# A change to a kernel

A Trainium2 kernel in raw Bass. Each change is traced through the code before it is run; then its result is given, and at the end why.

## The inputs

From the reference program:

~~~python
D_MODEL = 1024
BATCH = 1
SEQ = 512
DEPTH = 1
CHUNK = 64
N_META = 16
LN_EPS = 1e-5
RMS_EPS = 1e-6
HG_HEADS = 8
HG_DK = 128
HG_DV = D_MODEL // HG_HEADS
HG_K_WIDTH = HG_HEADS * HG_DK
HG_V_WIDTH = HG_HEADS * HG_DV
LRU_WIDTH = D_MODEL
LRU_BLOCKS = 8
LRU_BLOCK = LRU_WIDTH // LRU_BLOCKS
CONV_W = 4
LRU_C = 8.0
SPLIT_SIZES = (HG_K_WIDTH, HG_K_WIDTH, HG_V_WIDTH, HG_V_WIDTH, LRU_WIDTH, LRU_WIDTH, D_MODEL, D_MODEL)
IN_COLS = 2 * HG_K_WIDTH + 2 * HG_V_WIDTH + 2 * LRU_WIDTH + 2 * D_MODEL
N_EXPERTS = 64
TOP_K = 6
D_EXPERT = 256
D_SHARED = 256
ROUTED_SCALE = 2.5
EXPERT_BLOCK = 128
DEEPNORM_ALPHA = (2.0 * DEPTH) ** 0.25
DEEPNORM_BETA = (8.0 * DEPTH) ** -0.25
kernel_name = 'hybrid_hgrn2_rglru_moe_block'
~~~

The reference program's inputs, by name, type and shape:

~~~text
x: float32 [1, 512, 1024]
meta_tokens: float32 [16, 1024]
ln_in_g: float32 [1024]
ln_in_b: float32 [1024]
w_in: float32 [1, 1024, 8192]
b_in: float32 [1, 8192]
hg_lb_logits: float32 [2, 1024]
hg_norm_g: float32 [1, 128]
conv_w: float32 [1, 4, 1024]
conv_b: float32 [1, 1024]
lru_wa: float32 [1, 8, 128, 128]
lru_ba: float32 [1, 1024]
lru_wx: float32 [1, 8, 128, 128]
lru_bx: float32 [1, 1024]
lru_lambda: float32 [1, 1024]
w_out: float32 [1, 1024, 1024]
ln1_g: float32 [1, 1024]
ln1_b: float32 [1, 1024]
router_w: float32 [1, 1024, 64]
router_bias: float32 [1, 64]
we_gate: float32 [1, 64, 1024, 256]
we_up: float32 [1, 64, 1024, 256]
we_down: float32 [1, 64, 256, 1024]
ws_gate: float32 [1, 1024, 256]
ws_up: float32 [1, 1024, 256]
ws_down: float32 [1, 256, 1024]
ln2_g: float32 [1, 1024]
ln2_b: float32 [1, 1024]
~~~

## The kernel

This version passes the check below. Parts that the changes do not touch are left out, as marked.

~~~python
from contextlib import ExitStack
import numpy as np
import concourse.bass as bass
from concourse import mybir
P = 128
D = 1024
KB = D // P
META = 16
T = 512
TA = META + T
TT = T // P
HEADS = 8
GROUPS = 8
GQ, GF, GV, GO, GX, GL, GHG, GLRU = range(8)
PAIRS = GROUPS // 2
PARTS = 4
W_ORDER = (GF, GV, GQ, GX, GO, GL, GHG, GLRU)
EARLY = 2
CHUNK = 64
# ... lines 20 to 29 left out
QUAD = 4
QUADS_MAX = ITEMS // QUAD
CHUNK_W = 2048
CHUNKS = 3
PAIR = 2
RING = CHUNKS * QUAD
TAB = 5
MERGED_CHUNK = 4
FAR = 4096.0
ALPHA = 2.0 ** 0.25
LN_EPS, RMS_EPS = 1e-5, 1e-6
# ... lines 41 to 52 left out
class Steps:
    def __init__(self, eng, sem, base=0):
        self.eng, self.sem, self.base, self.n = eng, sem, base, 0
    def __call__(self, ins):
        self.n += 1
        ins.then_inc(self.sem, 1)
        self.eng.wait_ge(self.sem, self.base + self.n)
    def add(self, ins):
        self.n += 1
        ins.then_inc(self.sem, 1)
    def sync(self):
        self.eng.wait_ge(self.sem, self.base + self.n)
def program(nc, a, out, stop=9, dbg=None):
    with ExitStack() as whole:
        sems = {}
        def sem(name):
            if name not in sems:
                sems[name] = whole.enter_context(nc.semaphore(name))
            return sems[name]
        top = [(nc.sbuf_base + 63) // 64 * 64]
        def sb(name, shape, dt=F32, at=None):
            size = int(np.prod(shape[1:])) * (2 if dt == BF16 else 4)
            if at is None:
                at = top[0]
                top[0] += (size + 63) // 64 * 64
                assert top[0] <= nc.sbuf_usable_end, (name, top[0])
            return nc.alloc_sbuf_tensor_at(name, shape, dt, offset=at)
        pair = [whole.enter_context(nc.psum_tensor(f"pair{i}", [P, 1024], F32)) for i in range(4)]
        banks = [pair[i // 2][:, (i % 2) * 512:(i % 2) * 512 + 512] for i in range(8)]
        mem = {}
        mem["ident"] = sb("ident", [P, P])
        mem["ones"] = sb("ones", [P, P])
        mem["acc"] = sb("acc", [P, TT, D])
        raw_at = top[0]
# ... lines 87 to 95 left out
        mem["h1_rows"] = nc.dram_tensor("h1_rows", (T, D), F32, kind="Internal").ap()
        mem["w_raw"] = sb("w_raw", [P, PAIRS, 2, D])
        after_w = top[0]
        front(nc, a, sem, sb, banks, mem, stop, dbg, top, raw_at, ring_end, phase, after_w)
        if stop <= 2:
            return
        top[0] = after_w
        out_and_route(nc, a, sem, sb, banks, pair, mem, stop, dbg, top, phase)
        if stop <= 3:
            return
        top[0] = phase
        experts(nc, a, sem, sb, banks, pair, mem, stop, dbg)
        if stop <= 4:
            dump(nc, sem, dbg, mem["acc"][:, :, :])
            return
        top[0] = phase
        output_norm(nc, a, sem, sb, mem, out)
def project_out(pe, mem, banks, t, n, j):
    return pe.matmul(banks[2 * (t % 2) + n][:, :], mem["merged"][:, j, t * P:(t + 1) * P],
                     mem["w_raw"][:, j // 2, j % 2, n * 512:(n + 1) * 512], start=(j == 0), stop=(j == HEADS - 1))
def front(nc, a, sem, sb, banks, mem, stop, dbg, top, raw_at, ring_end, phase, after_w):
    ident, ones, acc, merged, w_raw = (mem[n] for n in ("ident", "ones", "acc", "merged", "w_raw"))
    low, low_end = [raw_at], raw_at + MERGED_CHUNK * CHUNK_W * 4
    def sb_low(name, shape):
        at = low[0]
        low[0] += int(np.prod(shape[1:])) * 4
        assert low[0] <= low_end
        return sb(name, shape, at=at)
    top[0] = raw_at + (MERGED_CHUNK + 2) * CHUNK_W * 4
    hT = [sb(f"hT{n}", [P, KB, TA], F32R) for n in range(2)]
    par = [sb(f"par{s}", [P, NCOL]) for s in range(2)]
    lw = [sb(f"lw{s}", [P, 2, P]) for s in range(2)]
    cols = sb("cols", [P, 2, KB])
    cmask = sb("cmask", [P, CHUNK])
    mid, mid_end = [top[0]], phase
    def sb_mid(name, shape):
        at = mid[0]
        mid[0] += (int(np.prod(shape[1:])) * 4 + 63) // 64 * 64
        assert mid[0] <= mid_end, (name, mid, mid_end)
        return sb(name, shape, at=at)
    assert top[0] <= ring_end
# ... lines 137 to 144 stand in the diff
    def load_pair(sp, j, m):
        sp.dma_start(w_raw[:, m], a["w_in"][j, :, m]).then_inc(sem(f"w_here_{m}"), 16)
    def split_hi(act, j, n):
# ... lines 148 to 259 stand in the diff
        b = sb_low("b", [P, TA])
        q = sb_low("q", [P, T])
        eq = sb_low("eq", [P, T])
# ... lines 263 to 269 stand in the diff
        vt = sb("vt", [P, TT, P])
        vm = sb_mid("vm", [META, P])
        sc = sb_low("sc", [P, TT, CHUNK])
        S = sb_low("S", [P, NCH, P])
        vT = sb("vT", [P, TA])
        o2 = vT[:, 0:T]
        rms = sb("rms", [P, T])
        y = sb("y", [P, T])
        xr = sb_mid("xr", [P, CONV_W - 1 + TA])
        xc = sb_mid("xc", [P, TA])
        rr = sb_mid("rr", [P, TA])
        ii = sb_mid("ii", [P, TA])
        la = sb_mid("la", [P, TA])
        pp = sb_mid("pp", [P, TA])
        u = sb_mid("u", [P, TA])
# ... lines 285 to 291 stand in the diff
        split_at = (slice(0, TA // 2), slice(TA // 2, TA))
        wide = {GF: (BF_, BQ_), GV: (BV_, BX_), GX: (BX_, BF_)}
        halves = lambda t: t[:, :].rearrange("p (t h s) -> p t h s", t=TT, h=2)
        of_half = lambda bank: bank[:, 0:TT * CHUNK].rearrange("p (t s) -> p t s", t=TT)
        chunked = lambda t: t.rearrange("p (c s) -> p c s", c=NCH)
# ... lines 297 to 305 stand in the diff
                        sp.wait_ge(sem("w_lo_ready"), GROUPS * (j - 1) + 6 + 2 * m)
                        sp.wait_ge(sem("all_cols_here"), 16)
                    load_pair(sp, j, m)
                    if m == 0 and params:
                        load_params(sp, j, s)
            load_head(1, 1)
            with sp.Fori(1, HEADS // 2) as r:
# ... lines 313 to 320 stand in the diff
                for s in range(2):
                    j = 2 * r + s
                    def project(g, bank=None):
                        n = W_ORDER.index(g)
                        to = [(wide[g][i][:, 0:TA // 2], split_at[i]) for i in range(2)] if bank is None else \
# ... lines 326 to 331 stand in the diff
                                                     start=(k == 0 and m == 0), stop=(k == KB - 1 and m == 2))
                        return last
                    pe.wait_ge(sem("hg_taken"), j + 1)
                    pe.wait_ge(sem("l_taken"), j + 1)
                    project(GF).then_inc(pe_sem["f_done"], 1)
                    pe.wait_ge(sem("o_taken"), j + 1)
                    pe.wait_ge(sem("lru_taken"), j + 1)
                    project(GV).then_inc(pe_sem["v_done"], 1)
                    pe.wait_ge(sem("f_taken"), j + 1)
                    project(GQ, BQ_).then_inc(pe_sem["q_done"], 1)
                    pe.wait_ge(sem("v_taken"), j + 1)
                    pe.wait_ge(sem("ri_taken"), j + 1)
                    for t in range(TT):
                        pe.transpose(BV_[:, t * P:(t + 1) * P], vT[:, META + t * P:META + (t + 1) * P], ident[:])
                    pe.transpose(B7[0:META, 128:256], vT[:, 0:META], ident[:]).then_inc(pe_sem["vt_done"], 1)
                    project(GX).then_inc(pe_sem["x_done"], 1)
                    pe.wait_ge(sem("vt_taken"), j + 1)
                    project(GO, BV_).then_inc(pe_sem["o_done"], 1)
                    pe.wait_ge(sem("q_taken"), j + 1)
                    project(GL, BQ_).then_inc(pe_sem["l_done"], 1)
# ... lines 352 to 354 left out
                    pe.transpose(B7[0:META, 256:384], k_st[:, 0:META], ident[:]).then_inc(pe_sem["kt_done"], 1)
# ... lines 356 to 362 left out
                    last.then_inc(pe_sem["ri_done"], 1)
# ... lines 364 to 371 left out
                    last.then_inc(pe_sem["sc_done"], 1)
# ... lines 373 to 378 left out
                    last.then_inc(pe_sem["kv_done"], 1)
                    pe.wait_ge(sem("x_taken"), j + 1)
                    project(GHG, BF_).then_inc(pe_sem["hg_done"], 1)
# ... lines 382 to 391 left out
                    last.then_inc(pe_sem["out_done"], 1)
                    project(GLRU, BX_).then_inc(pe_sem["lru_done"], 1)
                    pe.wait_ge(sem("o2_ready"), j + 1)
                    pe.matmul(B5[:, 0:T], ones[:], o2, start=True, stop=True).then_inc(pe_sem["rms_done"], 1)
            for name in ("o_taken", "l_taken", "hg_taken", "lru_taken"):
                pe.wait_ge(sem(name), HEADS + 1)
            for j in range(HEADS):
                if j % 2 == 0:
                    pe.wait_ge(sem(f"w_here_{j // 2}"), 16 * (HEADS + 1))
                if j == HEADS - 1:
                    pe.wait_ge(sem("merged_done"), HEADS)
                for t in range(EARLY):
                    for n in range(2):
                        last = project_out(pe, mem, banks, t, n, j)
# ... lines 406 to 415 stand in the diff
                    c = lambda n: par[s][:, n:n + 1]
                    act.wait_ge(sem(f"par_here_{s}"), 16 * r + 16)
                    act.wait_ge(pe_sem["f_done"], j + 1)
                    for of, bank in zip(split_at, wide[GF]):
                        last = act.activation(sig_f[:, of], bank[:, 0:TA // 2], ACT.Sigmoid, bias=c(C_BF))
                    last.then_inc(sem("f_taken"), 1)
                    split_hi(act, j, 4)
                    act.wait_ge(sem("f_ready"), j + 1)
                    act.activation(u[:], f[:], ACT.Ln).then_inc(sem("lf_ready"), 1)
                    act.wait_ge(pe_sem["v_done"], j + 1)
                    for of, bank in zip(split_at, wide[GV]):
                        last = act.activation(vT[:, of], bank[:, 0:TA // 2], ACT.Identity, bias=c(C_BV))
                    last.then_inc(sem("v_taken"), 1)
                    split_hi(act, j, 5)
                    act.wait_ge(pe_sem["q_done"], j + 1)
                    act.activation(q_in[:], BQ_[:, 0:T], ACT.Sigmoid, bias=c(C_BQ)).then_inc(sem("sigq_ready"), 1)
                    split_hi(act, j, 6)
                    act.wait_ge(pe_sem["vt_done"], j + 1)
                    act.activation(vm[:], B7[0:META, 128:256], ACT.Copy)
                    act.activation(vt[:].rearrange("p t c -> p (t c)"), BV_[:, 0:T], ACT.Copy).then_inc(sem("vt_taken"), 1)
# ... lines 436 to 444 left out
                    act.wait_ge(pe_sem["x_done"], j + 1)
# ... lines 446 to 449 left out
                    act.wait_ge(pe_sem["o_done"], j + 1)
                    act.activation(sg[0][:], BV_[:, 0:T], ACT.Sigmoid, bias=c(C_BG)).then_inc(sem("sigo_ready"), 1)
                    split_hi(act, j + 1, 0)
                    act.wait_ge(pe_sem["l_done"], j + 1)
                    act.activation(gx[:], BQ_[:, 0:T], ACT.Identity, bias=c(C_BL)).then_inc(sem("l_taken"), 1)
                    act.wait_ge(pe_sem["kt_done"], j + 1)
                    act.activation(kTm[:], B7[0:META, 256:384], ACT.Copy)
                    act.activation(kT[:].rearrange("p t c -> p (t c)"), B4[:, 0:T], ACT.Copy).then_inc(sem("kt_taken"), 1)
                    split_hi(act, j + 1, 1)
                    act.wait_ge(pe_sem["ri_done"], j + 1)
                    act.activation(rr[:, 0:META], B7[:, 32:48], ACT.Sigmoid, bias=c(C_BA))
                    act.activation(rr[:, META:TA], B5[:, 0:T], ACT.Sigmoid, bias=c(C_BA))
                    act.activation(ii[:, 0:META], B7[:, 48:64], ACT.Sigmoid, bias=c(C_BI))
                    act.activation(ii[:, META:TA], B6[:, 0:T], ACT.Sigmoid, bias=c(C_BI)).then_inc(sem("ri_taken"), 1)
                    act.wait_ge(sem("ri_taken"), j + 2)
                    act.wait_ge(sem("gelu_arg"), j + 1)
                    act.activation(gt[:], gt[:], ACT.Sigmoid, scale=GELU_B).then_inc(sem("gelu_sig"), 1)
                    act.activation(la[:], rr[:], ACT.Exp, scale=own[s][:, 2:3])
                    act.activation(pp[:], rr[:], ACT.Tanh, scale=own[s][:, 3:4]).then_inc(sem("a_ready"), 1)
                    act.wait_ge(pe_sem["hg_done"], j + 1)
                    act.activation(sg[1][:], BF_[:, 0:T], ACT.Sigmoid, bias=c(C_BHG)).then_inc(sem("hg_taken"), 1)
                    split_hi(act, j + 1, 2)
                    act.wait_ge(pe_sem["out_done"], j + 1)
                    act.activation(halves(o2)[:, :, 0], of_half(B4), ACT.Square)
                    act.activation(halves(o2)[:, :, 1], of_half(B6), ACT.Square).then_inc(sem("o2_ready"), 1)
                    act.wait_ge(pe_sem["lru_done"], j + 1)
                    act.activation(sg[2][:], BX_[:, 0:T], ACT.Sigmoid, bias=c(C_BLRU)).then_inc(sem("lru_taken"), 1)
                    split_hi(act, j + 1, 3)
                    act.wait_ge(sem("u2_ready"), j + 1)
                    act.activation(pp[:], pp[:], ACT.Sqrt, scale=2.0).then_inc(sem("u_root"), 1)
                    act.wait_ge(pe_sem["rms_done"], j + 1)
                    act.activation(rms[:], B5[:, 0:T], ACT.Sqrt, bias=eps[:], scale=1.0 / P).then_inc(sem("rms_ready"), 1)
        @block.vector
# ... lines 483 to 488 stand in the diff
            v.wait_ge(sem("all_cols_here"), 16)
            st0(v.tensor_scalar(lam[:, 5], all_cols[:, 0], -1.0, None, ALU.mult))
            st0.add(v.tensor_scalar(lam[:, 2], lam[:, 5], 0.0, None, ALU.max))
# ... lines 492 to 497 stand in the diff
            st0(v.tensor_scalar(t_, e_, 2.0, None, ALU.add))
            st0(v.reciprocal(t_, t_))
            st0(v.tensor_tensor(t_, t_, e_, ALU.mult))
            st0(v.tensor_tensor(s2, t_, t_, ALU.mult))
            st0(v.tensor_scalar(ac, s2, 2.0 / 15, 2.0 / 13, ALU.mult, ALU.add))
            for n in (11, 9, 7, 5, 3, 1):
                st0(v.tensor_tensor(ac, ac, s2, ALU.mult))
                st0(v.tensor_scalar(ac, ac, 2.0 / n, None, ALU.add))
            st0(v.tensor_tensor(ac, ac, t_, ALU.mult))
# ... lines 507 to 515 stand in the diff
                    st = Steps(v, sem("dve2_step"), N * j + st0.n)
                    c = lambda n: par[s][:, n:n + 1]
                    v.wait_ge(sem(f"par_here_{s}"), 16 * r + 16)
                    st(v.tensor_copy(own[s][:], derived[:, bass.ds(j, 1)].rearrange("p a n -> p (a n)")))
                    v.wait_ge(sem("f_taken"), j + 1)
                    st(v.tensor_scalar(f[:], sig_f[:], own[s][:, 1:2], own[s][:, 0:1], ALU.mult, ALU.add))
                    v.tensor_scalar(kk[:], f[:], -1.0, 1.0, ALU.mult, ALU.add).then_inc(sem("f_ready"), 1)
                    v.wait_ge(sem("lf_ready"), j + 1)
                    st(v.tensor_tensor_scan(b[:], reset[:], u[:], 0.0, ALU.mult, ALU.add))
                    b4 = b[:, META:TA].rearrange("p (c i s) -> p c i s", c=NCH, i=NSUB)
                    mid = b4[:, :, :, SUB // 2 - 1:SUB // 2]
                    bc = chunked(b[:, META:TA])
                    st.add(v.tensor_tensor(chunked(k_st[:, META:TA]), bc[:, :, CHUNK - 1:CHUNK].broadcast_to([P, NCH, CHUNK]),
                                           bc, ALU.subtract))
                    v.tensor_tensor(k_st[:, 0:META], b[:, META - 1:META].broadcast_to([P, META]), b[:, 0:META],
                                    ALU.subtract).then_inc(sem("kst_arg"), 1)
                    for i in range(NSUB):
                        n = SUB * (i + 1)
                        st.add(v.tensor_tensor(k_in[:, i, :, 0:n], mid[:, :, i].broadcast_to([P, NCH, n]),
                                               bc[:, :, 0:n], ALU.subtract))
                    v.tensor_tensor(eq[:].rearrange("p (c i s) -> p (c i) s", c=NCH, i=NSUB),
                                    b4.rearrange("p c i s -> p (c i) s"),
                                    mid.rearrange("p c i s -> p (c i) s").broadcast_to([P, NCH * NSUB, SUB]),
                                    ALU.subtract).then_inc(sem("args_ready"), 1)
# ... lines 540 to 569 left out
                    v.wait_ge(pe_sem["sc_done"], j + 1)
# ... lines 571 to 573 left out
                    v.wait_ge(pe_sem["kv_done"], j + 1)
# ... lines 575 to 586 left out
                    st(v.reciprocal(u[:], u[:]))
# ... lines 588 to 593 left out
                    st(v.tensor_tensor(gx[:], gx[:], pp[:, META:TA], ALU.mult))
                    v.wait_ge(sem("lru_taken"), j + 2)
                    st(v.tensor_tensor(gx[:], gx[:], sg[2][:], ALU.mult))
                    v.wait_ge(sem("rms_ready"), j + 1)
                    st(v.reciprocal(y[:], rms[:]))
                    for h, bank in enumerate((B4, B6)):
                        st(v.scalar_tensor_tensor(halves(y)[:, :, h], of_half(bank), c(C_NG), halves(y)[:, :, h],
                                                  ALU.mult, ALU.mult))
                    v.wait_ge(sem("o_taken"), j + 2)
# ... lines 603 to 619 stand in the diff
                for n in range(PARTS):
                    split_lo(pool, j + 1, n)
    if stop <= 2:
        dump(nc, sem, dbg, merged[:, :, :])
def load_chunk(sp, a, raw, sem, slot, expert, c):
    src = a["w_gate_up"][expert, :, c] if c < 2 else a["w_down"][expert]
# ... lines 626 to 628 left out
def out_and_route(nc, a, sem, sb, banks, pair, mem, stop, dbg, top, phase):
    ident, ones, acc, merged, raw = (mem[n] for n in ("ident", "ones", "acc", "merged", "raw"))
    h1_rows = mem["h1_rows"]
    g1 = sb("g1", [P, D])
    b1 = sb("b1", [P, D])
    h1T = sb("h1T", [P, KB, T])
    rw = sb("rw", [P, KB, E])
    rbias = sb("rbias", [P, E])
    ws_gu = sb("ws_gu", [P, KB, 2 * F])
    ws_dn = sb("ws_dn", [P, 2, D])
    stats = sb("stats1", [P, TT, 2, 6])
    mv = sb("mv1", [P, TT, 2])
    rs = sb("rs1", [P, TT, 2])
    before = sb("before", [P, P])
# ... lines 643 to 649 left out
    with nc.Block() as block:
        @block.sync
        def _(sp):
            sp.dma_start(g1[:], a["norm_rows"][2:3].broadcast_to([P, D])).then_inc(sem("ln1_here"), 16)
            sp.dma_start(b1[:], a["norm_rows"][3:4].broadcast_to([P, D])).then_inc(sem("ln1_here"), 16)
            for t, n in ((rw, "router_w"), (rbias, "router_bias"), (before, "before"), (before2, "before2"),
                         (steps64, "steps64"), (steps4, "steps4"), (e_col, "e_col"), (iota, "iota"),
                         (onehot, "onehot"), (tok, "tok")):
                src = a[n].broadcast_to([P, E]) if n == "router_bias" else a[n]
                sp.dma_start(t[:], src).then_inc(sem("route_here"), 16)
            sp.dma_start(ws_gu[:], a["ws_gate_up"]).then_inc(sem("shared_here"), 16)
            sp.dma_start(ws_dn[:], a["ws_down"]).then_inc(sem("shared_here"), 16)
            for t in range(TT):
                for c in range(CHUNKS):
                    if ring_slot(t, c) not in (MERGED_CHUNK, MERGED_CHUNK + 1):
                        load_chunk(sp, a, raw, sem, ring_slot(t, c), t, c)
            for t in range(TT):
                sp.wait_ge(sem("h1_ready"), t + 1)
                sp.dma_start(h1_rows[t * P:(t + 1) * P], acc[:, t]).then_inc(sem("h1_stored"), 16)
        @block.tensor
        def _(pe):
            for t in range(EARLY, TT):
                pe.wait_ge(sem("mix_taken"), t - 1)
                for n in range(2):
                    for j in range(HEADS):
                        last = project_out(pe, mem, banks, t, n, j)
                last.then_inc(sem("mix_done"), 1)
            for t in range(TT):
                pe.wait_ge(sem("h1_ready"), t + 1)
                if t >= 2:
                    pe.wait_ge(sem("h1T_taken"), t - 1)
                for k in range(KB):
                    last = pe.transpose(pair[2 + t % 2][:, k * P:(k + 1) * P], acc[:, t, k::KB], ident[:])
                last.then_inc(sem("h1T_done"), 1)
        @block.vector
        def _(v):
            st = Steps(v, sem("ln1_step"))
            def normed(t):
                v.wait_ge(sem("std1_ready"), t + 1)
                st(v.reciprocal(rs[:, t, 0:1], rs[:, t, 1:2]))
                st(v.tensor_scalar(acc[:, t], acc[:, t], mv[:, t, 0:1], rs[:, t, 0:1], ALU.subtract, ALU.mult))
                st(v.tensor_tensor(acc[:, t], acc[:, t], g1[:], ALU.mult))
                v.tensor_tensor(acc[:, t], acc[:, t], b1[:], ALU.add).then_inc(sem("h1_ready"), 1)
            def mixed(t):
                v.wait_ge(sem("mix_done"), t + 1)
                v.scalar_tensor_tensor(acc[:, t], acc[:, t], ALPHA, pair[t % 2][:, :], ALU.mult, ALU.add)\
                 .then_inc(sem("mix_taken"), 1)
                v.wait_ge(sem("mix_taken"), t + 1)
                st.add(v.bn_stats(stats[:, t, 0], acc[:, t, 0:512]))
                st(v.bn_stats(stats[:, t, 1], acc[:, t, 512:1024]))
                st(v.bn_aggr(mv[:, t], stats[:, t]))
                v.tensor_scalar(rs[:, t, 0:1], mv[:, t, 1:2], LN_EPS, None, ALU.add).then_inc(sem("var1_ready"), 1)
            for t in range(EARLY):
                mixed(t)
            v.wait_ge(sem("ln1_here"), 32)
            for t in range(TT):
                normed(t)
                if t + EARLY < TT:
                    mixed(t + EARLY)
        @block.scalar
        def _(act):
            def root(t):
                act.wait_ge(sem("var1_ready"), t + 1)
                act.activation(rs[:, t, 1:2], rs[:, t, 0:1], ACT.Sqrt).then_inc(sem("std1_ready"), 1)
            for t in range(EARLY):
                root(t)
            for t in range(TT):
                if t + EARLY < TT:
                    root(t + EARLY)
                act.wait_ge(sem("h1T_done"), t + 1)
                act.activation(h1T[:, :, t * P:(t + 1) * P], pair[2 + t % 2][:, :].rearrange("p (k c) -> p k c", k=KB),
                               ACT.Copy).then_inc(sem("h1T_taken"), 1)
    top[0] = phase
# ... lines 723 to 731 left out
    norm = sb("norm", [P, TT, 2])
# ... lines 733 to 742 left out
    with nc.Block() as block:
        R, PO, W_, SM = banks[0], banks[1], banks[6], banks[7]
        @block.sync
        def _(sp):
            for n in (MERGED_CHUNK, MERGED_CHUNK + 1):
                load_chunk(sp, a, raw, sem, n, n // CHUNKS, n % CHUNKS)
        @block.tensor
        def _(pe):
# ... lines 751 to 801 left out
        def _(act):
            act.wait_ge(sem("logits_done"), 1)
            act.activation(sc[:].rearrange("p t e -> p (t e)"), R[:, 0:TT * E], ACT.Sigmoid).then_inc(sem("scores_ready"), 1)
            for j in range(2):
                act.wait_ge(sem("shared_up_done"), j + 1)
                act.activation(aT[:, j], banks[2 + j][:, :], ACT.Silu).then_inc(sem("silu_ready"), 1)
            act.wait_ge(sem("pwT_done"), 1)
            act.activation(pwT[:].rearrange("p t c -> p (t c)"), PO[:, :], ACT.Copy).then_inc(sem("pwT_ready"), 1)
        @block.vector
        def _(v):
            st = Steps(v, sem("route_step"))
# ... lines 813 to 843 left out
            for j in range(2):
                v.wait_ge(sem("silu_ready"), j + 1)
                v.wait_ge(sem("shared_up_done"), j + 3)
                v.tensor_tensor(aT[:, j], aT[:, j], banks[4 + j][:, :], ALU.mult).then_inc(sem("a_shared_ready"), 1)
# ... lines 848 to 881 left out
    if stop <= 3:
        dump(nc, sem, dbg, acc[:, :, :])
def experts(nc, a, sem, sb, banks, pair, mem, stop, dbg):
    ident, acc, raw, iota = (mem[n] for n in ("ident", "acc", "raw", "iota"))
    slot_of, table, h1_rows = mem["slot_of"], mem["table"], mem["h1_rows"]
    both = range(PAIR)
# ... lines 888 to 910 left out
    with nc.Block() as block:
        @block.sync
        def _(sp):
            sp.dma_start(tok_row[:], a["tok_row"]).then_inc(sem("tok_row_here"), 16)
            with sp.Fori(1, quads(sp)) as q:
                for h in both:
                    us = [PAIR * h + s for s in both]
                    e = [sp.value_load(mem["expert_of"][0:1, bass.ds(QUAD * q + u, 1)], min_val=0, max_val=E - 1)
                         for u in us]
                    for c in range(2):
                        sp.wait_ge(sem("gu_done"), 2 * (PAIR * q + h - PAIR) + c + 1)
                        for u, expert in zip(us, e):
                            load_chunk(sp, a, raw, sem, ring_slot(u, c), expert, c)
                    sp.wait_ge(sem("y_done"), 2 * (PAIR * q + h - PAIR) + 2)
                    for u, expert in zip(us, e):
                        load_chunk(sp, a, raw, sem, ring_slot(u, 2), expert, 2)
        @block.tensor
        def _(pe):
# ... lines 929 to 1000 left out
        def _(act):
# ... lines 1002 to 1007 left out
            with act.Fori(0, quads(act)) as q:
                for h in both:
# ... lines 1010 to 1014 left out
                    act.activation(aT[:].rearrange("p j s -> p (j s)"), AT, ACT.Copy).then_inc(sem("aT_ready"), 1)
# ... lines 1016 to 1021 left out
        def _(v):
            def build(p, h, q):
                at = slot_of[:, bass.ds(QUAD * q + PAIR * h, PAIR)].rearrange("p u t -> p t u")\
# ... lines 1025 to 1051 left out
            v.sem_inc(sem("sum_free"), ADDS)
            v.wait_ge(sem("tok_row_here"), 16)
            n_quads = quads(v)
            with v.Fori(0, n_quads) as q:
                for h in both:
# ... lines 1057 to 1066 left out
                    for m in range(2):
                        cols = slice(m * 512, (m + 1) * 512)
                        v.wait_ge(sem("y_hi_ready"), 2 * p + m + 1)
                        v.scalar_tensor_tensor(y_lo[:, cols], Y[m], w_now[:, 0:1], y_hi[:, cols].bitcast(F32),
                                               ALU.mult, ALU.subtract).then_inc(sem("y_ready"), 1)
            add_up(PAIR * n_quads)
        @block.gpsimd
        def _(pool):
            def gather(p, h):
                pool.wait_ge(sem("idx_ready"), p + 1)
                pool.sem_inc(sem("gather_begun"), 1)
                pool.wait_ge(sem("h1_stored"), 16 * TT)
                pool.indirect_dma_start(xg[h][:], None, h1_rows, bass.IndirectOffsetOnAxis(ap=idx[h][:, 0:1], axis=0))\
                    .then_inc(sem(f"xg_here_{h}"), 16)
            pool.memset(ST[1][:].bitcast(F32), 0.0).then_inc(sem("ST_ready"), 1)
            for y in (y_hi, y_lo):
                pool.memset(y[:].bitcast(F32), 0.0).then_inc(sem("y_ready"), 1)
            gather(0, 0)
            gather(1, 1)
            n_quads = quads(pool)
            with pool.Fori(0, n_quads) as q:
                for h in both:
                    gather(PAIR * q + h + 2, h)
            for h in both:
                pool.wait_ge(sem(f"xg_here_{h}"), 16 * n_quads + 16)
def output_norm(nc, a, sem, sb, mem, out):
    acc = mem["acc"]
    g2 = sb("g2", [P, D])
    b2 = sb("b2", [P, D])
    stats = sb("stats2", [P, TT, 2, 6])
    mv = sb("mv2", [P, TT, 2])
    rs = sb("rs2", [P, TT, 2])
    with nc.Block() as block:
        @block.sync
        def _(sp):
            sp.dma_start(g2[:], a["norm_rows"][4:5].broadcast_to([P, D])).then_inc(sem("ln2_here"), 16)
            sp.dma_start(b2[:], a["norm_rows"][5:6].broadcast_to([P, D])).then_inc(sem("ln2_here"), 16)
            for t in range(TT):
                sp.wait_ge(sem("out_ready"), t + 1)
                sp.dma_start(out[t * P:(t + 1) * P], acc[:, t]).then_inc(sem("stored"), 16)
            sp.wait_ge(sem("stored"), 16 * TT)
        @block.scalar
        def _(act):
            for t in range(TT):
                act.wait_ge(sem("var2_ready"), t + 1)
                act.activation(rs[:, t, 1:2], rs[:, t, 0:1], ACT.Sqrt).then_inc(sem("std2_ready"), 1)
        @block.vector
        def _(v):
            st = Steps(v, sem("ln2_step"))
            def stats_of(t):
                st(v.bn_stats(stats[:, t, 0], acc[:, t, 0:512]))
                st(v.bn_stats(stats[:, t, 1], acc[:, t, 512:1024]))
                st(v.bn_aggr(mv[:, t], stats[:, t]))
                v.tensor_scalar(rs[:, t, 0:1], mv[:, t, 1:2], LN_EPS, None, ALU.add).then_inc(sem("var2_ready"), 1)
            stats_of(0)
            for t in range(TT):
                if t + 1 < TT:
                    stats_of(t + 1)
                v.wait_ge(sem("std2_ready"), t + 1)
                st(v.reciprocal(rs[:, t, 0:1], rs[:, t, 1:2]))
                st(v.tensor_scalar(acc[:, t], acc[:, t], mv[:, t, 0:1], rs[:, t, 0:1], ALU.subtract, ALU.mult))
                v.wait_ge(sem("ln2_here"), 32)
                st(v.tensor_tensor(acc[:, t], acc[:, t], g2[:], ALU.mult))
                v.tensor_tensor(acc[:, t], acc[:, t], b2[:], ALU.add).then_inc(sem("out_ready"), 1)
def dump(nc, sem, dbg, ap):
    with nc.Block() as block:
        @block.sync
        def _(sp):
            sp.dma_start(dbg, ap).then_inc(sem("dumped"), 16)
            sp.wait_ge(sem("dumped"), 16)
# ... lines 1137 to 1192 left out
~~~

## The check

Each version is built for the chip and then run in the instruction-level simulator with its race detector on. The run must end, and the outputs must be finite and agree with the reference within bounds. A version can fail by a data race, a semaphore race, a deadlock, NaN or inf, wrong values, a read of memory that it has not written, or a refusal by the build. The simulator fills memory that was never written with NaN and refuses most reads of bytes that still belong to an earlier tile. The race detector takes semaphore waits and drains, with what follows from them, as order. Queue order serves between TensorE's matmuls and transposes, except in the row-tile case below; on another engine it does not order a compute instruction's write after an earlier compute instruction's read, whatever the distance. It also counts as data races, when nothing orders them, two engines on one PSUM bank and 32-partition quadrant, reads included; two matmuls from different row tiles of one tiling mode into one bank and quadrant; and two Pool instructions in which different Q7 cores both read or both write the same 16 partitions, the cores being counted from each operand's start partition. A wait on an engine's compute instruction covers its earlier compute instructions. Most reads of SBUF or PSUM bytes last written under another tensor's name are refused, padding included.

## Change 1, to the kernel above

~~~diff
--- before.py
+++ after.py
@@ -137,8 +137,6 @@
     top[0] = after_w
     w = sb("w_parts", [P, PARTS, 2, D], F32R)
     reset = sb("reset", [P, TA])
-    g_row = sb("g_row", [P, D], at=low_end + 4 * T * 4)
-    b_row = sb("b_row", [P, D], at=low_end + 6 * T * 4)
     def load_params(sp, j, s):
         sp.dma_start(par[s][:], a["head_cols"][j]).then_inc(sem(f"par_here_{s}"), 16)
         sp.dma_start(lw[s][:], a["lru_w"][j]).then_inc(sem(f"lw_here_{s}"), 16)
@@ -148,112 +146,24 @@
         act.wait_ge(sem(f"w_here_{n // 2}"), 16 * j + 16)
         act.activation(w[:, n % PARTS, 0], w_raw[:, n // 2, n % 2], ACT.Copy).then_inc(sem("w_hi_ready"), 1)
     def split_lo(pool, j, n):
-        pool.wait_ge(sem("w_hi_ready"), GROUPS * j + n + 1)
+        pool.wait_ge(sem("w_hi_ready"), GROUPS * j + n)
         pool.tensor_tensor(w[:, n % PARTS, 1], w_raw[:, n // 2, n % 2], w[:, n % PARTS, 0].bitcast(F32),
                            ALU.subtract).then_inc(sem("w_lo_ready"), 1)
-    def residual(eng, st, t):
-        st(eng.tensor_tensor(acc[:, t], acc[:, t], g_row[:], ALU.mult))
-        st(eng.tensor_tensor(acc[:, t], acc[:, t], b_row[:], ALU.add))
-    both = top[0]
-    with nc.Block() as block:
-        xin = sb("xin", [P, TT + 1, D])
-        stats = sb("stats", [P, TT + 1, 2, 6])
-        mv = sb("mv", [P, TT + 1, 2])
-        rs = sb("rs", [P, TT + 1, 2])
-        h = [sb_low(f"h{n}", [P, T]) for n in range(4)]
-        hm = sb_low("hm", [P, KB, META])
-        x_here = [sem(f"x_here{t}") for t in range(TT + 1)]
-        consts, rows_here = sem("consts_here"), sem("rows_here")
-        var_ready, std_ready, xn_ready = sem("var_ready"), sem("std_ready"), sem("xn_ready")
-        tr_ready = sem("tr_ready")
-        @block.sync
-        def _(sp):
-            for t in range(TT):
-                sp.dma_start(xin[:, t], a["x"][t * P:(t + 1) * P]).then_inc(x_here[t], 16)
-            sp.dma_start(xin[0:META, TT], a["meta"]).then_inc(x_here[TT], 16)
-            sp.dma_start(ident[:], a["ident"]).then_inc(consts, 16)
-            sp.dma_start(cols[:, 0:2], a["norm_cols"]).then_inc(consts, 16)
-            sp.dma_start(cmask[:], a["cmask"]).then_inc(consts, 16)
-            sp.dma_start(reset[:], a["reset"]).then_inc(consts, 16)
-            load_pair(sp, 0, 0)
-            load_params(sp, 0, 0)
-            for m in range(1, PAIRS):
-                load_pair(sp, 0, m)
-            sp.dma_start(g_row[:], a["norm_rows"][0:1].broadcast_to([P, D])).then_inc(rows_here, 16)
-            sp.dma_start(b_row[:], a["norm_rows"][1:2].broadcast_to([P, D])).then_inc(rows_here, 16)
-        @block.vector
-        def _(v):
-            st = Steps(v, sem("dve_step"))
-            st.add(v.memset(ones[:], 1.0))
-            for t in range(TT + 1):
-                n = P if t < TT else META
-                v.wait_ge(x_here[t], 16)
-                st.add(v.bn_stats(stats[0:n, t, 0], xin[0:n, t, 0:512]))
-                st(v.bn_stats(stats[0:n, t, 1], xin[0:n, t, 512:1024]))
-                st(v.bn_aggr(mv[0:n, t], stats[0:n, t]))
-                v.tensor_scalar(rs[0:n, t, 0:1], mv[0:n, t, 1:2], LN_EPS, None, ALU.add).then_inc(var_ready, 1)
-            for t in range(TT + 1):
-                n = P if t < TT else META
-                v.wait_ge(std_ready, t + 1)
-                st(v.reciprocal(rs[0:n, t, 0:1], rs[0:n, t, 1:2]))
-                v.tensor_scalar(acc[:, t] if t < TT else xin[0:n, t], xin[0:n, t], mv[0:n, t, 0:1], rs[0:n, t, 0:1],
-                                ALU.subtract, ALU.mult).then_inc(xn_ready, 1)
-            v.wait_ge(consts, 64)
-            for k in range(KB):
-                v.wait_ge(sem("h_ready"), k + 1)
-                st(v.tensor_copy(hT[0][:, k, META:TA], h[k % 4][:]))
-                v.tensor_tensor(hT[1][:, k, META:TA], h[k % 4][:], hT[0][:, k, META:TA].bitcast(F32), ALU.subtract)\
-                 .then_inc(sem("h_split"), 1)
-            v.wait_ge(tr_ready, KB + 1)
-            for k in range(KB):
-                st.add(v.tensor_scalar(hm[:, k], banks[4][:, k * META:(k + 1) * META], cols[:, 0, k:k + 1],
-                                       cols[:, 1, k:k + 1], ALU.mult, ALU.add))
-            st.sync()
-            st(v.tensor_copy(hT[0][:, :, 0:META], hm[:]))
-            v.tensor_tensor(hT[1][:, :, 0:META], hm[:], hT[0][:, :, 0:META].bitcast(F32), ALU.subtract)
-        @block.scalar
-        def _(act):
-            for t in range(TT + 1):
-                n = P if t < TT else META
-                act.wait_ge(var_ready, t + 1)
-                act.activation(rs[0:n, t, 1:2], rs[0:n, t, 0:1], ACT.Sqrt).then_inc(std_ready, 1)
-            act.wait_ge(consts, 64)
-            for k in range(KB):
-                act.wait_ge(tr_ready, k + 1)
-                if k >= 4:
-                    act.wait_ge(sem("h_split"), k - 3)
-                act.activation(h[k % 4][:], banks[k % 4][:, 0:T], ACT.Identity, scale=cols[:, 0, k:k + 1],
-                               bias=cols[:, 1, k:k + 1]).then_inc(sem("h_ready"), 1)
-                if k % 2:
-                    split_hi(act, 0, k // 2)
-        @block.tensor
-        def _(pe):
-            pe.wait_ge(consts, 64)
-            pe.wait_ge(xn_ready, TT + 1)
-            for k in range(KB):
-                if k >= 4:
-                    pe.wait_ge(sem("h_ready"), k - 3)
-                for t in range(TT):
-                    last = pe.transpose(banks[k % 4][:, t * P:(t + 1) * P], acc[:, t, k::KB], ident[:])
-                last.then_inc(tr_ready, 1)
-            for k in range(KB):
-                last = pe.transpose(banks[4][:, k * META:(k + 1) * META], xin[0:META, TT, k::KB],
-                                    ident[0:META, 0:META])
-            last.then_inc(tr_ready, 1)
-        @block.gpsimd
-        def _(pool):
-            for n in range(PARTS):
-                split_lo(pool, 0, n)
-    if stop <= 1:
-        dump(nc, sem, dbg, acc[:, :, :])
-        return
-    top[0] = both
     low[0] = raw_at
     with nc.Block() as block:
         all_cols = sb("all_cols", [P, 3, HEADS])
         lam = sb("lam", [P, 6, HEADS])
         derived = sb("derived", [P, HEADS, 4])
         own = [sb(f"own{s}", [P, 4]) for s in range(2)]
+        eps = sb("eps", [P, 1])
+        both = top[0]
+        xin = sb("xin", [P, TT + 1, D])
+        stats = sb("stats", [P, TT + 1, 2, 6])
+        mv = sb("mv", [P, TT + 1, 2])
+        rs = sb("rs", [P, TT + 1, 2])
+        hx = [sb_low(f"hx{n}", [P, T]) for n in range(4)]
+        hm = sb_low("hm", [P, KB, META])
+        top[0], low[0] = both, raw_at
         sig_f = sb_low("sig_f", [P, TA])
         f = sb_low("f", [P, TA])
         kk = sb_low("kk", [P, TA])
@@ -263,7 +173,10 @@
         eb = sb_low("eb", [P, T])
         q_in = sb_low("q_in", [P, T])
         q_st = sb_low("q_st", [P, T])
+        rows_at = low[0]
         k_in = sb_low("k_in", [P, NSUB, NCH, CHUNK])
+        g_row = sb("g_row", [P, D], at=rows_at)
+        b_row = sb("b_row", [P, D], at=rows_at + D * 4)
         k_st = sb("k_st", [P, TA])
         kT = sb("kT", [P, TT, P])
         kTm = sb_mid("kTm", [META, P])
@@ -285,7 +198,6 @@
         gx = sb_mid("gx", [P, T])
         gt = sb_mid("gt", [P, T])
         sg = [sb(f"sg{i}", [P, T]) for i in range(3)]
-        eps = sb("eps", [P, 1])
         BF_, BQ_, BV_, BX_ = banks[0], banks[1], banks[2], banks[3]
         B4, B7 = banks[6], banks[7]
         B5, B6 = banks[4], banks[5]
@@ -297,9 +209,25 @@
         per_head = ("f_done q_done v_done vt_done x_done o_done l_done hg_done lru_done kt_done ri_done sc_done "
                     "kv_done out_done rms_done").split()
         pe_sem = {n: sem("pe_" + n) for n in per_head}
+        order = (TT,) + tuple(range(TT))
+        rows = lambda t: P if t < TT else META
+        normed = lambda t: acc[:, t] if t < TT else xin[0:META, TT]
+        HI_ON_ACT = (2, 5)
         @block.sync
         def _(sp):
             sp.dma_start(all_cols[:], a["all_cols"]).then_inc(sem("all_cols_here"), 16)
+            sp.dma_start(xin[0:META, TT], a["meta"]).then_inc(sem(f"x_here{TT}"), 16)
+            for t in range(TT):
+                sp.dma_start(xin[:, t], a["x"][t * P:(t + 1) * P]).then_inc(sem(f"x_here{t}"), 16)
+                if t == 0:
+                    sp.dma_start(ident[:], a["ident"]).then_inc(sem("ident_here"), 16)
+                    sp.dma_start(cols[:, 0:2], a["norm_cols"]).then_inc(sem("cols_here"), 16)
+            load_pair(sp, 0, 0)
+            load_params(sp, 0, 0)
+            sp.dma_start(cmask[:], a["cmask"]).then_inc(sem("masks_here"), 16)
+            sp.dma_start(reset[:], a["reset"]).then_inc(sem("masks_here"), 16)
+            for m in range(1, PAIRS):
+                load_pair(sp, 0, m)
             def load_head(j, s, params=True):
                 for m in range(PAIRS):
                     if m < 2:
@@ -313,8 +241,25 @@
                 for s in range(2):
                     load_head(2 * r + s, s)
             load_head(HEADS, 0, False)
+            sp.wait_ge(pe_sem["sc_done"], HEADS)
+            sp.dma_start(g_row[:], a["norm_rows"][0:1].broadcast_to([P, D])).then_inc(sem("rows_here"), 16)
+            sp.dma_start(b_row[:], a["norm_rows"][1:2].broadcast_to([P, D])).then_inc(sem("rows_here"), 16)
         @block.tensor
         def _(pe):
+            pe.wait_ge(sem("ident_here"), 16)
+            pe.wait_ge(sem("xn_ready"), 1)
+            for k in range(KB):
+                last = pe.transpose(banks[KB - 1][:, k * META:(k + 1) * META], xin[0:META, TT, k::KB],
+                                    ident[0:META, 0:META])
+            last.then_inc(sem("meta_turned"), 1)
+            for t in range(TT):
+                pe.wait_ge(sem("xn_ready"), t + 2)
+                for k in range(KB):
+                    if t == 0 and k == KB - 1:
+                        pe.wait_ge(sem("meta_split"), 1)
+                    last = pe.transpose(banks[k][:, t * P:(t + 1) * P], acc[:, t, k::KB], ident[:])
+                    if t == TT - 1:
+                        last.then_inc(sem("tr_ready"), 1)
             for name in ("o_taken", "ri_taken", "l_taken", "hg_taken", "lru_taken"):
                 pe.sem_inc(sem(name), 1)
             with pe.Fori(0, HEADS // 2) as r:
@@ -326,6 +271,10 @@
                             [(bank[:, 0:T], slice(META, TA))]
                         pe.wait_ge(sem("w_lo_ready"), GROUPS * j + n + 1)
                         for k in range(KB):
+                            if g == GF:
+                                if k == 0:
+                                    pe.wait_ge(sem("h_ready"), 2)
+                                pe.wait_ge(sem("h_split"), k + 1)
                             for m, (pw, ph) in enumerate(((0, 0), (0, 1), (1, 0))):
                                 for o, of in to:
                                     last = pe.matmul(o, w[:, n % PARTS, pw, k * P:(k + 1) * P], hT[ph][:, k, of],
@@ -406,10 +355,36 @@
             last.then_inc(sem("mix_done"), EARLY)
         @block.scalar
         def _(act):
+            def root(i):
+                t, n = order[i], rows(order[i])
+                act.wait_ge(sem("var_ready"), i + 1)
+                act.activation(rs[0:n, t, 1:2], rs[0:n, t, 0:1], ACT.Sqrt).then_inc(sem("std_ready"), 1)
+            def norm(i):
+                t, n = order[i], rows(order[i])
+                act.wait_ge(sem("scale_ready"), i + 1)
+                act.activation(normed(t), xin[0:n, t], ACT.Identity, scale=rs[0:n, t, 0:1], bias=rs[0:n, t, 1:2])\
+                   .then_inc(sem("xn_ready"), 1)
             act.wait_ge(sem("eps_ready"), 1)
             act.wait_ge(sem("lam_ready"), 1)
             act.activation(lam[:, 1], lam[:, 0], ACT.Exp)
             act.activation(derived[:, :, 0], derived[:, :, 1], ACT.Sigmoid).then_inc(sem("elam_ready"), 1)
+            root(0)
+            for i in range(TT):
+                root(i + 1)
+                norm(i)
+            norm(TT)
+            act.wait_ge(sem("cols_here"), 16)
+            for k in range(KB):
+                act.wait_ge(sem("tr_ready"), k + 1)
+                if k >= 4:
+                    act.wait_ge(sem("h_split"), k - 3)
+                act.activation(hx[k % 4][:], banks[k][:, 0:T], ACT.Identity, scale=cols[:, 0, k:k + 1],
+                               bias=cols[:, 1, k:k + 1]).then_inc(sem("h_ready"), 1)
+                if k in HI_ON_ACT:
+                    act.wait_ge(sem("h_ready"), k + 1)
+                    act.activation(hT[0][:, k, META:TA], hx[k % 4][:], ACT.Copy).then_inc(sem("h_hi"), 1)
+                if k in (1, 4, 7):
+                    split_hi(act, 0, (1, 4, 7).index(k) + 1)
             with act.Fori(0, HEADS // 2) as r:
                 for s in range(2):
                     j = 2 * r + s
@@ -483,6 +458,7 @@
         def _(v):
             N = 38
             st0 = Steps(v, sem("dve2_step"))
+            st0.add(v.memset(ones[:], 1.0))
             st0.add(v.memset(k_in[:], 0.0))
             st0.add(v.memset(xr[:, 0:3], 0.0))
             v.memset(eps[:], RMS_EPS).then_inc(sem("eps_ready"), 1)
@@ -492,6 +468,33 @@
             st0.add(v.tensor_tensor(derived[:, :, 1], all_cols[:, 1], all_cols[:, 2], ALU.subtract))
             st0(v.tensor_tensor(lam[:, 0], lam[:, 5], all_cols[:, 0], ALU.min))
             v.sem_inc(sem("lam_ready"), 1)
+            def stats_of(i):
+                t, n = order[i], rows(order[i])
+                v.wait_ge(sem(f"x_here{t}"), 16)
+                st0.add(v.bn_stats(stats[0:n, t, 0], xin[0:n, t, 0:512]))
+                st0(v.bn_stats(stats[0:n, t, 1], xin[0:n, t, 512:1024]))
+                st0(v.bn_aggr(mv[0:n, t], stats[0:n, t]))
+                v.tensor_scalar(rs[0:n, t, 0:1], mv[0:n, t, 1:2], LN_EPS, None, ALU.add).then_inc(sem("var_ready"), 1)
+            def scale_of(i):
+                t, n = order[i], rows(order[i])
+                v.wait_ge(sem("std_ready"), i + 1)
+                st0(v.reciprocal(rs[0:n, t, 0:1], rs[0:n, t, 1:2]))
+                v.scalar_tensor_tensor(rs[0:n, t, 1:2], mv[0:n, t, 0:1], -1.0, rs[0:n, t, 0:1],
+                                       ALU.mult, ALU.mult).then_inc(sem("scale_ready"), 1)
+            stats_of(0)
+            for i in range(TT):
+                stats_of(i + 1)
+                scale_of(i)
+                if i == 1:
+                    col = lambda n: cols[:, n].rearrange("p (k m) -> p k m", m=1).broadcast_to([P, KB, META])
+                    v.wait_ge(sem("cols_here"), 16)
+                    v.wait_ge(sem("meta_turned"), 1)
+                    st0(v.tensor_tensor(hm[:], banks[KB - 1][:, 0:P].rearrange("p (k m) -> p k m", k=KB), col(0), ALU.mult))
+                    st0(v.tensor_tensor(hm[:], hm[:], col(1), ALU.add))
+                    st0(v.tensor_copy(hT[0][:, :, 0:META], hm[:]))
+                    v.tensor_tensor(hT[1][:, :, 0:META], hm[:], hT[0][:, :, 0:META].bitcast(F32), ALU.subtract)\
+                     .then_inc(sem("meta_split"), 1)
+            scale_of(TT)
             v.wait_ge(sem("elam_ready"), 1)
             e_, t_, s2, ac = lam[:, 1], lam[:, 3], lam[:, 4], lam[:, 5]
             st0.add(v.tensor_scalar(derived[:, :, 1], derived[:, :, 0], -1.0, 1.0, ALU.mult, ALU.add))
@@ -507,9 +510,18 @@
             st0(v.tensor_tensor(ac, ac, lam[:, 2], ALU.add))
             st0.add(v.tensor_scalar(derived[:, :, 2], ac, -8.0, None, ALU.mult))
             st0(v.tensor_scalar(derived[:, :, 3], ac, 8.0, None, ALU.mult))
-            v.wait_ge(sem("rows_here"), 32)
-            for t in range(TT // 2):
-                residual(v, st0, t)
+            for k in range(KB):
+                v.wait_ge(sem("h_ready"), k + 1)
+                if k in HI_ON_ACT:
+                    v.wait_ge(sem("h_hi"), HI_ON_ACT.index(k) + 1)
+                else:
+                    st0(v.tensor_copy(hT[0][:, k, META:TA], hx[k % 4][:]))
+                v.tensor_tensor(hT[1][:, k, META:TA], hx[k % 4][:], hT[0][:, k, META:TA].bitcast(F32), ALU.subtract)\
+                 .then_inc(sem("h_split"), 1)
+            v.wait_ge(sem("w_hi_ready"), 1)
+            v.wait_ge(sem("w_lo_ready"), 1)
+            v.tensor_tensor(w[:, 1, 1], w_raw[:, 0, 1], w[:, 1, 0].bitcast(F32), ALU.subtract).then_inc(sem("w_lo_ready"), 1)
+            v.wait_ge(sem("masks_here"), 32)
             with v.Fori(0, HEADS // 2) as r:
                 for s in range(2):
                     j = 2 * r + s
@@ -603,17 +615,23 @@
                     st(v.tensor_tensor(y[:], y[:], sg[0][:], ALU.mult))
                     v.wait_ge(sem("hg_taken"), j + 2)
                     st(v.tensor_tensor(y[:], y[:], sg[1][:], ALU.mult))
-                    v.wait_ge(sem("residual_done"), 1)
                     v.tensor_tensor(merged[:, bass.ds(j, 1), :].rearrange("p a t -> p (a t)"), y[:], gx[:],
                                     ALU.add).then_inc(sem("merged_done"), 1)
                     assert st.n == N, st.n
+            st1 = Steps(v, sem("residual_step"))
+            v.wait_ge(sem("rows_here"), 32)
+            for t in range(TT):
+                st1(v.tensor_tensor(acc[:, t], acc[:, t], g_row[:], ALU.mult))
+                st1(v.tensor_tensor(acc[:, t], acc[:, t], b_row[:], ALU.add))
         @block.gpsimd
         def _(pool):
-            gst = Steps(pool, sem("pool_step"))
-            pool.wait_ge(sem("rows_here"), 32)
-            for t in range(TT // 2, TT):
-                residual(pool, gst, t)
-            pool.sem_inc(sem("residual_done"), 1)
+            pool.wait_ge(sem("w_here_0"), 16)
+            pool.tensor_copy(w[:, 0, 0], w_raw[:, 0, 0]).then_inc(sem("w_hi_first"), 1)
+            pool.wait_ge(sem("w_hi_first"), 1)
+            pool.tensor_tensor(w[:, 0, 1], w_raw[:, 0, 0], w[:, 0, 0].bitcast(F32), ALU.subtract).then_inc(sem("w_lo_ready"), 1)
+            pool.wait_ge(sem("w_lo_ready"), 2)
+            for n in range(2, PARTS):
+                split_lo(pool, 0, n)
             with pool.Fori(0, HEADS) as j:
                 for n in range(PARTS, GROUPS):
                     split_lo(pool, j, n)
~~~

### Trace

1. Hunks in order.
- Setup: `g_row`/`b_row` lose their place at `low_end`.
- `split_lo`: threshold drops to `GROUPS * j + n`. `residual` and the whole first Block go.
- Allocations: `eps` moves above `both`. `xin`, `stats`, `mv`, `rs` sit at `both`, and `hx0..3`, `hm` at `raw_at`, where later head buffers start too. `g_row`/`b_row` go at `rows_at`, under `k_in`.
- Sync: the input loads, `ident_here`, `cols_here`, `masks_here`; the row loads move behind `sc_done`.
- Tensor: the meta transpose into bank 7 and x transposes into banks 0-7; `h_split`/`h_ready` waits in GF.
- Scalar: `root`, `norm`, `hx`, some `hT[0]` copies, `split_hi` for parts 1, 2, 3.
- Vector: `ones`, statistics, meta split, `h_split`, low part 1; the `residual_done` wait goes; the residual runs at the end.
- Pool: both halves of part 0, then low parts 2 and 3.

2. Does the lower `w_hi_ready` threshold fit? Scalar increments for n = 1, 2, 3, so the prologue ends at 3. Head 0 adds parts 4..7 (counts 4..7), then the next head's 0..3 (counts 8..11). Part n of head j has count 8j+n, exactly the new wait. The last Pool wait is 8*8+3 = 67, and the scalar total is 3+64 = 67.

3. `w_lo_ready` now has two writers. Pool gives 1. Vector does `v.wait_ge(sem("w_lo_ready"), 1)` before giving 2. Pool does `pool.wait_ge(sem("w_lo_ready"), 2)` before 3 and 4. Each increment is ordered after the previous, so no value can be met two ways. PE's `GROUPS * j + n + 1` and the loader's waits (6, then 8, for head 1) keep their meaning, and all eight lows of a head precede the loads after m=1.

4. Part 0's data. Pool waits `w_here_0`, copies, and waits `w_hi_first` before reading `w[:, 0, 0]` back. Both instructions start at partition 0, so the cores keep their own partitions. Vector's part 1 waits `w_hi_ready` 1, which scalar gives after its own `w_here_0` wait. Pool, SBUF only, already wrote F32R through `split_lo`; a copy into F32R adds no new operand memory. Rounding by a Pool copy is not stated by the Trainium skill, but low is computed from the hi actually stored.

5. Startup waits run by hand. Vector: stats(0), stats(1), scale(0), stats(2), scale(1), meta split. Scalar: root(0), root(1), norm(0), root(2), norm(1). scale(0) needs `std_ready` 1 from root(0). norm(0) needs `scale_ready` 1. PE's meta transpose needs `xn_ready` 1 from norm(0), and gives `meta_turned`, which vector awaits after scale(1). root(2) needs `var_ready` 3, from stats(2), already before the meta split. On the last trip stats(4) gives `var_ready` 5, then root(4), norm(3), scale(4), norm(4). No cycle. Earlier, scalar needs `lam_ready`, which vector gives before stats(0), so that pair closes too.

6. `rs`: vector's variance goes to column 0; scalar's root to column 1; `reciprocal` overwrites column 0 after `std_ready`. `scalar_tensor_tensor` overwrites column 1, which the reciprocal read; could that write pass the read? `st0(...)` waits for the reciprocal. norm computes x*r + (-m*r), correct, with 16 rows for meta. Its in-place `xin[0:META, TT]` write follows vector's statistics reads through `scale_ready`.

7. Bank 7. Meta fills columns 0-127 (8x16). Vector reads it; PE writes it next at t=0, k=7 only after `meta_split`, which follows the `hm` read. Meanwhile PE is in banks 0-6. `cols[:, n]` becomes [P, 8, 1] broadcast to [P, 8, 16]; only one input is PSUM. Scalar reads bank k after `tr_ready` k+1, by which time PE's last write to that bank is done, so the PSUM page's rule against two engines in one bank at once holds.

8. Does PE's first head start too early? GF writes banks 0 and 1 and waits `h_ready` 2, after scalar's reads of both. It then waits `h_split` k+1 before each k. After k=7, `h_split` 8 implies `h_ready` 8, so GV's banks 2, 3 and everything later are free. Meta columns of both `hT` were written before `meta_split`, which PE passed. Later heads pass these waits at once.

9. `hx` ring. At k=4..7 scalar waits `h_split` k-3, after vector's read of slot k-4. Scalar's own copy for k=2 reads `hx[2]`; its rewrite at k=6 waits `h_split` 3, which follows `h_hi` 1. At k=2 and 5 vector waits `h_hi` 1 and 2; scalar waits its own `h_ready` before the copy. Closed by those waits.

10. Overlays. `hx` takes 4*2048 = 8192 bytes and `hm` 512, to 8704. Four 2112-byte buffers and five 2048-byte ones precede `k_in`: 18688. The opening `memset(k_in)` therefore misses `hx` and `hm`. `sig_f`, `f`, `kk`, `b`, `q` overlap them, but the first write waits `f_done`, after all `h_split`. `xin` under `k_st`, `vT` and the rest is closed by the same chain, scalar and PE reads included (`h_ready`, `tr_ready` precede). `eps` and `own` lie below `both`, outside it.

11. The row loads. `g_row` and `b_row` take 8192 bytes; `k_in` with four subblocks takes 4*8*64*4 = 8192, assuming NSUB 4 (a left-out constant). The loads wait `sc_done` 8, after the last head's score matmuls. The exact score and mask lines are left out, yet `k_in` belongs to the scores. Vector awaits `rows_here` 32, the full total of two DMAs. With the rows out of merged's area, the removed `residual_done` wait guards nothing.

12. Residual. `acc` was written by scalar and read by PE long before; `h_split` chains both. Each `st1` waits, so `mixed(t)` in the next Block sees finished data. Projection there writes PSUM only.

13. Constants. `cmask` and `reset` are awaited together by vector (32) before its loop; `ones` precedes by vector order and reaches PE through later waits. Step totals: `st0.n` is read after all prologue steps, and N stays 38 as no counted step left the head. Space grows by about 640 bytes at the `xin` peak: with about 208 KiB usable, printed items give about 204864, plus left-out tables, so no limit can be shown exceeded.

14. Nothing failed. The riskiest new access is the DMA into `g_row` over `k_in`, closed by `sp.wait_ge(pe_sem["sc_done"], HEADS)`; next is bank 7's reuse, closed by `pe.wait_ge(sem("meta_split"), 1)`. The forecast is that the version passes, with some doubt for unseen lines and total space.

Verdict before the run: it passes the check (chance of passing: 82 in 100).

### Result

The version passed the check. It also gave the right result on a Trainium2 chip.

## Why change 1 passed

A near version failed with a semaphore race:

~~~text
SemaphoreRace: DVE (I-1526) increments semaphore 130:w_lo_ready from 1 to 2 and is not ordered after PE (I-323)'s wait for it >= 1, which can be met by Pool (I-1901) (incremented it to 1) and also by this update: on hardware the wait may pass after either.
~~~

From that version to this one:

~~~diff
--- before.py
+++ after.py
@@ -520,4 +520,5 @@
                  .then_inc(sem("h_split"), 1)
             v.wait_ge(sem("w_hi_ready"), 1)
+            v.wait_ge(sem("w_lo_ready"), 1)
             v.tensor_tensor(w[:, 1, 1], w_raw[:, 0, 1], w[:, 1, 0].bitcast(F32), ALU.subtract).then_inc(sem("w_lo_ready"), 1)
             v.wait_ge(sem("masks_here"), 32)
~~~

The place that could most easily have broken is `w_lo_ready`, which Pool and Vector now both increment in the prologue. PE's first projection waits `pe.wait_ge(sem("w_lo_ready"), GROUPS * j + n + 1)`, which is 1 for j = 0, n = 0. That 1 must mean Pool has written `w[:, 0, 1]`.

`w_hi_ready` at 1 shows only that scalar wrote the high half of part 1; it says nothing of Pool's subtract for part 0. Without the added `v.wait_ge(sem("w_lo_ready"), 1)`, nothing puts Vector's part-1 increment after Pool's. The near version's message says so: PE (I-323)'s wait for >= 1 can be met by Pool (I-1901) and by DVE (I-1526). Let through by Vector's, PE could read `w[:, 0, 1]` before Pool wrote it (not run).

With the wait, Vector's increment can only take 1 to 2, so 1 is always Pool's. `pool.wait_ge(sem("w_lo_ready"), 2)` then holds Pool's parts 2 and 3 behind Vector's, which keeps PE's next thresholds single-sourced as well. The deciding rule comes from the message: a wait that can be met by one engine's increment must not be one that an unordered increment from another engine can meet in its place.

The trace in hindsight. Step 3 decided it: it names the two writers and quotes the very line that the near version lacks, though step 14 ranks the row loads and bank 7 as riskier. The recount agrees: 67 for `w_hi_ready` in step 2, 18688 bytes before `k_in` in step 10, 640 bytes of growth and 204864 in step 13. Step 11 rested on a guess, NSUB 4, and on left-out score lines; step 13 left the space total open. The pass settles that the build finds room, that the Pool copy into the F32R tile is accepted, and that the row loads over `k_in` raise no race; the chip run gave right values.

To carry over. When a change lets a second engine increment a semaphore that counts finished parts, check that each increment is ordered after the increments that a consumer's earlier wait counts, or after that wait itself, so that every threshold a consumer waits for can be reached only by the part it names.
